# A change to a kernel

A Trainium2 kernel in Tile for eight cores. Each change is traced through the code before it is run; then its result is given, and at the end why.

## The inputs

From the reference program:

~~~python
D_MODEL = 2048
BATCH = 1
SEQ = 512
DEPTH = 1
D_MIX = D_MODEL
ROPE_THETA = 10000.0
RMS_EPS = 1e-6
NEG_INF = -1e30
TINY = 1e-30
Q_BLOCK = 128
WIDTH_A = D_MIX // 2
HEAD_DIM_A = 128
N_HEADS_A = WIDTH_A // HEAD_DIM_A
N_KV_A = 2
GROUP_A = N_HEADS_A // N_KV_A
KV_A = N_KV_A * HEAD_DIM_A
CMP_BLOCK = 32
CMP_STRIDE = 16
CMP_HIDDEN = 256
SEL_BLOCK = 64
SEL_TOPK = 16
SEL_Q_CHUNK = 32
WIN_A = 512
FORCE_SCORE = 1e4
WIDTH_B = D_MIX - WIDTH_A
HEAD_DIM_B = 64
N_HEADS_B = WIDTH_B // HEAD_DIM_B
N_KV_B = 2
GROUP_B = N_HEADS_B // N_KV_B
KV_B = N_KV_B * HEAD_DIM_B
WIN_B = 128
IN_SIZES = (WIDTH_A, KV_A, KV_A, KV_A, KV_A, KV_A, KV_A, WIDTH_A, 3 * N_HEADS_A,
            WIDTH_B, KV_B, KV_B, WIDTH_B)
D_IN = 2 * WIDTH_A + 6 * KV_A + 3 * N_HEADS_A + 2 * WIDTH_B + 2 * KV_B
kernel_name = 'nsa_swa_sink_hybrid_block'
_drawn_inputs = setup_float32
def setup_float32(seed: int = 0) -> dict:
    key = jax.random.key(0)
    ks = jax.random.split(key, 12)
    def nrm(k, shape, scale):
        return jax.random.normal(k, shape, jnp.float32) * scale
    flat_in = CMP_BLOCK * HEAD_DIM_A
    return {
        'x': nrm(ks[0], (BATCH, SEQ, D_MODEL), 1.0),
        'w_in': nrm(ks[1], (DEPTH, D_MODEL, D_IN), D_MODEL ** -0.5),
        'cmp_k_w1': nrm(ks[2], (DEPTH, flat_in, CMP_HIDDEN), flat_in ** -0.5),
        'cmp_k_w2': nrm(ks[3], (DEPTH, CMP_HIDDEN, HEAD_DIM_A), CMP_HIDDEN ** -0.5),
        'cmp_v_w1': nrm(ks[4], (DEPTH, flat_in, CMP_HIDDEN), flat_in ** -0.5),
        'cmp_v_w2': nrm(ks[5], (DEPTH, CMP_HIDDEN, HEAD_DIM_A), CMP_HIDDEN ** -0.5),
        'cmp_k_pos': nrm(ks[6], (DEPTH, CMP_BLOCK, HEAD_DIM_A), 0.1),
        'cmp_v_pos': nrm(ks[7], (DEPTH, CMP_BLOCK, HEAD_DIM_A), 0.1),
        'sinks': nrm(ks[8], (DEPTH, N_HEADS_B), 1.0),
        'w_out': nrm(ks[9], (DEPTH, D_MIX, D_MODEL), D_MIX ** -0.5),
        'norm_g': 1.0 + nrm(ks[10], (DEPTH, D_MODEL), 0.01),
        'final_g': 1.0 + nrm(ks[11], (D_MODEL,), 0.01),
    }
def setup_float32(seed=0):
    import zlib
    import numpy as np
    out = dict(_drawn_inputs(seed))
    spreads = {}
    factors = {'cmp_k_w1': 2.782,
     'cmp_k_w2': 2.803,
     'cmp_k_pos': 8.0,
     'cmp_v_pos': 12.824,
     'sinks': 36.586,
     'norm_g': 8.0,
     'final_g': 33.758}
    for name, (base, spread) in spreads.items():
        noise = np.random.default_rng([zlib.crc32(name.encode()), seed]).standard_normal(out[name].shape)
        drawn = base * np.exp(spread * noise) if base else spread * noise
        out[name] = __import__('jax').numpy.asarray(drawn.astype(out[name].dtype))
    for name, factor in factors.items():
        out[name] = (out[name] * factor).astype(out[name].dtype)
    return out
def setup_inputs():
    return {k: jnp.asarray(v).astype(jnp.bfloat16) for k, v in setup_float32(0).items()}
~~~

## The kernel

This version passes the check below.

~~~python
import contextlib
import numpy as np
import concourse.bass as bass
from concourse import mybir
from concourse.libnrt import PhysicalAddress, get_dma_mask_from_physical, logical_to_physical_core_id
bf = mybir.dt.bfloat16
fh = mybir.dt.float16
f32 = mybir.dt.float32
AF = mybir.ActivationFunctionType
OP = mybir.AluOpType
AX = mybir.AxisListType
RG = [list(range(8))]
NEG = -1e30
def input_shard_spec():
    a = ("core_a", "core_b", "hbm")
    return {
        "cmp_k_w1": (None, a, None),
        "cmp_v_w1": (None, a, None),
        "cmp_k_pos": (None, a, None),
        "cmp_v_pos": (None, a, None),
        "sinks": (None, ("core_a", "core_b")),
        "w_out": (None, None, a),
        "final_g": (a,),
    }
def _tables():
    import ml_dtypes
    tok = np.stack([np.r_[np.arange(0, 128), np.arange(384, 512)],
                    np.r_[np.arange(128, 256), np.arange(256, 384)]])
    inv128 = 10000.0 ** (-np.arange(0, 128, 2) / 128)
    inv64 = 10000.0 ** (-np.arange(0, 64, 2) / 64)
    a128 = np.concatenate([inv128, inv128])[:, None]
    a64 = np.concatenate([inv64] * 4)[:, None]
    tq = np.zeros((2, 128, 4, 256), np.float32)
    for th in range(2):
        t = tok[th][None, :]
        tq[th, :, 0] = np.cos(a128 * t)
        tq[th, :, 1] = np.sin(a128 * t) * np.where(np.arange(128) < 64, 1, -1)[:, None]
        tq[th, :, 2] = np.cos(a64 * t)
        tq[th, :, 3] = np.sin(a64 * t)
    ab = np.zeros((8, 128, 2), np.float32)
    ab[:, :, 0] = 1.0
    ab[2:4, :, 0] = 0.0
    ab[2:4, :, 1] = 1.0
    tkb = np.zeros((8, 128, 2, 2, 32), np.float32)
    tkb[:, :, 0] = 1.0
    for th in range(2):
        for s in range(2):
            t = tok[th][s * 128:(s + 1) * 128][:, None]
            tkb[6 + th, :, 0, s] = np.cos(t * inv64[None])
            tkb[6 + th, :, 1, s] = np.sin(t * inv64[None])
    cm = np.zeros((2, 128, 66), np.float32)
    for th in range(2):
        for s in range(2):
            c = np.arange(32)[None]
            ok = (c * 16 + 31 <= tok[th][s * 128:(s + 1) * 128][:, None]) & (c < 31)
            cm[th, :, s * 32:(s + 1) * 32] = np.where(ok, 0, NEG)
            cm[th, :, 64 + s] = ok.any(1)
    b16 = ml_dtypes.bfloat16
    return (tq.reshape(2, 128, 1024).astype(np.float16), ab, tkb.reshape(8, 128, 128).astype(np.float16), cm.astype(b16))
def kernel(tc, ins, outs):
    nc = tc.nc
    out = outs[0][0].rearrange("(n p) d -> n p d", p=128)
    x = ins["x"][0]
    w_in = ins["w_in"][0]
    tq_d, ab_d, tkb_d, cm_d = [nc.inline_tensor(a, name="ct%d" % n) for n, a in enumerate(_tables())]
    sp, pe, dve, act, pool = nc.sync, nc.tensor, nc.vector, nc.scalar, nc.gpsimd
    vpid = dve.partition_id()
    vg = vpid // 4
    vth = vpid % 2
    ppid = pe.partition_id()
    pth = ppid % 2
    qpid = pool.partition_id()
    qth = qpid % 2
    Dep, Cls, Rsn = mybir.DependencyInfo, mybir.DependencyClass, mybir.DependencyReason
    def nosync(a, b):
        return
    def after(a, b):
        tc.add_manual_dep(a.ins, b.ins.name, Dep(Cls.Sync, Rsn.DATA), reason="gate")
    ET = mybir.EngineType
    with tc.sbuf_pool(name="sb", bufs=1) as sb, tc.sbuf_pool(name="wk", bufs=2) as wk, \
            tc.psum_pool(name="ps", bufs=2) as ps, contextlib.ExitStack() as stack, \
            tc.manual_schedule(engines={ET.PE, ET.DVE, ET.Activation, ET.SP, ET.Pool}):
        def mm_bank(shape, dt=f32):
            return ps.tile(shape, dt, name="mm", tag="mm", bufs=2)
        def ss_bank(shape, dt=f32):
            return ps.tile(shape, dt, name="ss", tag="ss", bufs=2)
        def tt_bank():
            return ps.tile([128, 8, 128], fh, name="tt", tag="tt", bufs=2)
        def tt32_bank(shape):
            return ps.tile(shape, f32, name="tt32", tag="tt", bufs=2)
        cexp = sb.tile([128, 2], f32, name="cexp")
        dve.memset(cexp[:], -0.5)
        ep = sb.tile([128, 2, 8], f32, name="ep")
        dve.memset(ep[:], 1e-6 / 8)
        ep2 = sb.tile([128, 16], f32, name="ep2")
        dve.memset(ep2[:], 1e-6 / 16)
        junk = sb.tile([128, 8], f32, name="junk")
        idt = sb.tile([128, 128], fh, name="idt")
        pm = sb.tile([128, 128], fh, name="pm")
        idh, pm64 = idt[:], pm[:]
        act.activation(junk[:, 0:2], cexp[:], AF.Abs_reciprocal_sqrt)
        gr = sb.tile([16, 128], bf, name="gr")
        gr2 = sb.tile([8, 128], bf, name="gr2")
        pool.dma_start(out=gr[:], in_=ins["norm_g"][0].rearrange("(k p) -> k p", p=128))
        pool.memset(idh, 0.0)
        pool.affine_select(out=idh, in_=idh, compare_op=OP.not_equal, fill=1.0, base=0, pattern=[[-1, 128]], channel_multiplier=1)
        pool.dma_start(out=gr2[0:4], in_=ins["cmp_k_pos"][0])
        pool.dma_start(out=gr2[4:8], in_=ins["cmp_v_pos"][0])
        xt = sb.tile([128, 2, 2048], bf, name="xt", tag="xt", bufs=1)
        xrow = x.rearrange("(n p) d -> n p d", p=128)
        w4 = w_in.rearrange("(k p) n -> p k n", p=128)
        wkk = sb.tile([128, 16, 256], bf, name="wkk", tag="w", bufs=4)
        for arm in tc.SwitchCoreId([ET.SP], n=128):
            par = arm.logical % 2
            rk = arm.logical % 8
            ck = rk // 2 * 256 + rk // 6 * 256 + 1024
            for c in range(0, 2048, 512):
                sp.dma_start(out=xt[:, 0, c:c + 512], in_=xrow[par, :, c:c + 512])
            sp.dma_start(out=xt[:, 1, 0:1024], in_=xrow[3 - par, :, 0:1024])
            sp.dma_start(out=wkk[:, 0:4], in_=w4[:, 0:4, ck:ck + 256])
            sp.dma_start(out=wkk[:, 4:8], in_=w4[:, 4:8, ck:ck + 256])
            sp.dma_start(out=xt[:, 1, 1024:2048], in_=xrow[3 - par, :, 1024:2048])
            for k in range(8, 16, 4):
                sp.dma_start(out=wkk[:, k:k + 4], in_=w4[:, k:k + 4, ck:ck + 256])
        pid = sp.partition_id()
        ci = pid // 2
        th = pid % 2
        def load_w(name, col, parts=1, gate=None, tag="w", bufs=4):
            t = sb.tile([128, 16, 256], bf, name=name, tag=tag, bufs=bufs)
            n = 16 // parts
            for q in range(parts):
                load_part(t, col, q * n, (q + 1) * n, gate if q == 0 else None)
            return t
        def load_part(t, col, k0, k1, gate):
            d = sp.dma_start(out=t[:, k0:k1], in_=w4[:, k0:k1, bass.ds(col, 256)])
            if gate is not None:
                after(d, gate)
        i2 = pid // 4
        i3 = pid // 6
        cv = ci * 512 + i2 * 652 + i3 * 652 + 1792
        wv = sb.tile([128, 16, 256], bf, name="wv", tag="w", bufs=4)
        for q in range(2):
            load_part(wv, cv, 4 * q, 4 * q + 4, None)
        tq = sb.tile([128, 4, 256], fh, name="tq")
        tqv = tq_d.rearrange("v p f -> p v f")[:, bass.ds(th, 1), :].rearrange("p v (a b) -> p (v a) b", a=4)
        sp.dma_start(out=tq[:, 0:2], in_=tqv[:, 0:2])
        ab = sb.tile([128, 2], f32, name="ab")
        sp.dma_start(out=ab[:], in_=ab_d.rearrange("v p f -> p v f")[:, bass.ds(pid, 1), :].rearrange("p v f -> p (v f)"))
        for q in range(2, 4):
            load_part(wv, cv, 4 * q, 4 * q + 4, None)
        tkb = sb.tile([128, 2, 2, 32], fh, name="tkb")
        sp.dma_start(out=tkb[:], in_=tkb_d.rearrange("v p f -> p v f")[:, bass.ds(pid, 1), :].rearrange("p v (a b c) -> p (v a) b c", a=2, b=2))
        wqa = load_w("wqa", ci * 256, 2)
        w1 = sb.tile([128, 2, 4, 256], bf, name="w1")
        vr = sb.tile([128, 8, 2, 128], fh, name="vr")
        kr = sb.tile([128, 8, 256], fh, name="kr")
        hr = sb.tile([128, 8, 128], fh, name="hr")
        yr = [sb.tile([128, 8, 256], bf, name="yr%d" % s) for s in range(2)]
        yb = [sb.tile([128, 8, 256], bf, name="yb%d" % s) for s in range(2)]
        er = [sb.tile([128, 8, 130], f32, name="er%d" % t) for t in range(4)]
        cc = stack.enter_context(tc.collective(replica_groups=RG, shared_outs=[t[:] for t in (kr, vr, hr, *yr, *yb, *er)], sems=11))
        nsem = iter(cc.sems)
        def exchange(dst_ap, src_ap, dst, a2a=False):
            sem = next(nsem)
            if a2a:
                n = cc.remote_dma_broadcast_einops(dst_ap, src_ap, remote_sem=sem, rearrange="R p S f -> S p R f")
            else:
                n = cc.remote_dma_broadcast_einops(dst_ap, src_ap, remote_sem=sem, repeat="R p f -> S p R f")
            cc.wait_inc(sem, n, acquire=[dst[:]])
        wz_ = sb.tile([128, 512], fh, name="wz_")
        dve.memset(wz_[:], 0)
        KB = sb.tile([128, 2, 4, 128], fh, name="KB")
        VB = sb.tile([128, 2, 2, 2, 128], fh, name="VB")
        Pc = sb.tile([128, 4, 128], fh, name="Pc")
        hsv = sb.tile([128, 2, 128], fh, name="hsv")
        KC = sb.tile([128, 2, 2, 33, 4], fh, name="KC")
        mkA = sb.tile([128, 8, 256], fh, name="mkA")
        mkB = sb.tile([128, 8, 256], fh, name="mkB")
        mk = sb.tile([128, 6, 128], bf, name="mk")
        mk1 = sb.tile([128, 4, 128], bf, name="mk1")
        mk0 = sb.tile([128, 3, 256], bf, name="mk0")
        pool.memset(mkA[:, :, 128:256], 0)
        ones = sb.tile([128, 128], fh, name="ones")
        dve.memset(ones[:], 16.0)
        wrm = ps.tile([128, 512], f32, name="oA", tag="oA", bufs=1)
        def warm(n):
            for _ in range(n):
                pe.matmul(wrm[:], wz_[:, 0:128], wz_[:], start=True, stop=True)
        pe.matmul(wrm[:, 0:128], wz_[:, 0:128], wz_[:, bass.ds(pth * 128, 128)], start=True, stop=True)
        warm(1)
        ssq = sb.tile([128, 2, 8], f32, name="ssq")
        rst = sb.tile([128, 2], f32, name="rst")
        hT = sb.tile([128, 16, 2, 128], fh, name="hT")
        hR = sb.tile([128, 16, 2, 128], fh, name="hR")
        rB = sb.tile([128, 2, 128], fh, name="rB")
        gf = sb.tile([128, 16], f32, name="gf")
        pg = ss_bank([128, 16])
        jna = sb.tile([128, 768], bf, name="jna", tag="y0", bufs=1)
        def jn():
            return wk.tile([128, 512], bf, name="jn", bufs=3)
        def msq(s):
            ms = mss[s] = wk.tile([128, 1], f32, name="ms")
            dve.scalar_tensor_tensor(junk[:, 0:8], ssq[:, s], 1.0 / 2048, ep[:, 0], OP.mult, OP.add, accum_out=ms[:])
        def rsq(s):
            act.activation(rst[:, s:s + 1], mss[s][:], AF.Abs_reciprocal_sqrt)
        mss = {}
        def diag(s, eng):
            dg = wk.tile([128, 128], fh, name="dg")
            eng.tensor_scalar(dg[:], idh, rst[:, s:s + 1], None, OP.mult)
            dgs.append(dg)
        mkf = mk[:].rearrange("p a b -> p (a b)")
        def masks_a():
            pool.memset(mk[:, 1], NEG)
            pool.memset(mk[:, 2], 0)
            pool.memset(mk1[:], 0)
            for m in (0, 3, 5):
                pool.affine_select(out=mk[:, m], in_=mk[:, 2], compare_op=OP.is_ge, fill=NEG, base=0, pattern=[[-1, 128]], channel_multiplier=1)
            pool.affine_select(out=mk[:, 4], in_=mk[:, 2], compare_op=OP.is_ge, fill=NEG, base=-1, pattern=[[1, 128]], channel_multiplier=-1)
        def masks_b():
            pool.tensor_copy(mk1[:, 1], mkf[:, bass.ds(qth * 128, 128)])
            pool.tensor_copy(mk1[:, 3], mkf[:, bass.ds(qth * 128 + 256, 128)])
            pool.tensor_copy(mk0[:, 0], mkf[:, bass.ds(qth * 256, 256)])
            pool.tensor_copy(mk0[:, 1], mkf[:, bass.ds(qth * 512, 256)])
            pool.tensor_copy(mk0[:, 2], mkf[:, bass.ds(qth * 128 + 384, 256)])
        dgs = []
        dve.tensor_copy(junk[:, 2:4], wz_[:, bass.ds(vpid // 6, 2)])
        dve.tensor_copy(junk[:, 2:4], wz_[:, bass.ds(vg + vpid % 4, 2)])
        pool.tensor_copy(junk[:, 4:6], wz_[:, bass.ds(qth, 2)])
        pR = ps.tile([128, 3, 128], f32, name="pR", tag="oB", bufs=1)
        def spread(s, eng):
            pe.matmul(pR[:, s], ones[:], dgs[s][:], start=True, stop=True)
            eng(rB[:, s], pR[:, s])
        def norm(s, q, eng):
            eng.tensor_tensor(hT[:, 4 * q:4 * q + 4, s], hR[:, 4 * q:4 * q + 4, s], rB[:, s:s + 1].to_broadcast([128, 4, 128]), OP.mult)
        def sqd(s, a, b, j):
            dve.scalar_tensor_tensor(jn()[:, 0:b - a], xt[:, s, a:b], 1.0, xt[:, s, a:b], OP.mult, OP.mult, accum_out=ssq[:, s, j:j + 1])
        def sqa(s, a, b, j):
            act.activation(jn()[:, 0:b - a], xt[:, s, a:b], AF.Square, accum_out=ssq[:, s, j:j + 1])
        dve.memset(ssq[:], 0)
        sqp = wk.tile([128, 2, 512], bf, name="tz", bufs=2)
        sqp2 = wk.tile([128, 256], bf, name="tz", bufs=2)
        pT = {}
        def tgroup(s, q):
            p = pT[s, q] = ((ss_bank, mm_bank, tt32_bank, tt32_bank), (ss_bank, mm_bank, ss_bank, tt32_bank))[s][q]([128, 4, 128])
            for k in range(4):
                kk = q * 4 + k
                pe.matmul(p[:, k], xt[:, s, kk * 128:(kk + 1) * 128], idh, start=True, stop=True)
        def evac(s, q, on_dve, parts=1, mid=None):
            p = pT[s, q]
            if on_dve:
                n = 4 // parts
                for a in range(0, 4, n):
                    dve.tensor_tensor(hR[:, q * 4 + a:q * 4 + a + n, s], p[:, a:a + n], gf[:, q * 4 + a:q * 4 + a + n].unsqueeze(2).to_broadcast([128, n, 128]), OP.mult)
            else:
                for k in range(4):
                    kk = q * 4 + k
                    if k == 2 and mid:
                        mid()
                    act.activation(hR[:, kk, s], p[:, k], AF.Copy, scale=gf[:, kk:kk + 1])
        def kpart(k0, k1):
            for k in range(k0, k1):
                for c in range(2):
                    pe.matmul(pk[:, c], wkk[:, k, c * 128:(c + 1) * 128], hR[:, k].rearrange("p s t -> p (s t)"), start=False, stop=(k == 15 and c == 1))
        tgroup(0, 0)
        pe.matmul(pg[:], gr[:], idh[0:16, 0:16], start=True, stop=True)
        tgroup(0, 1)
        tgroup(0, 2)
        tgroup(0, 3)
        for q in range(4):
            sqd(0, q * 512, q * 512 + 256, 2 * q)
            sqa(0, q * 512 + 256, q * 512 + 512, 2 * q + 1)
            if q == 1:
                dve.tensor_scalar(gf[:], pg[:], 1.0 / 16, None, OP.mult)
        evac(0, 0, True, 2)
        msq(0)
        evac(0, 1, False, 1, lambda: rsq(0))
        for c in range(2):
            pool.tensor_tensor(sqp[:, c], xt[:, 1, c * 512:c * 512 + 512], xt[:, 1, c * 512:c * 512 + 512], OP.mult)
        pool.tensor_tensor(sqp2[:], xt[:, 1, 1024:1280], xt[:, 1, 1024:1280], OP.mult)
        tgroup(1, 0)
        tgroup(1, 1)
        evac(1, 0, True, 2)
        diag(0, dve)
        evac(0, 2, True)
        evac(1, 1, False)
        pk = ps.tile([128, 2, 256], f32, name="pk", tag="oA", bufs=1)
        def kslot(st, k0, k1):
            for k in range(k0, k1):
                for c in range(2):
                    pe.matmul(pk[:, c, st * 128:st * 128 + 128], wkk[:, k, c * 128:(c + 1) * 128], hR[:, k, st], start=(k == 0 and c == 0 and st == 0), stop=False)
        kslot(0, 0, 4)
        kslot(1, 0, 4)
        spread(0, act.copy)
        kslot(0, 4, 8)
        tgroup(1, 2)
        tgroup(1, 3)
        kslot(1, 4, 8)
        pe.matmul(pR[:, 2, 0:8], gr2[:], idh[0:8, 0:8], start=True, stop=True)
        evac(0, 3, False)
        for c in range(2):
            dve.tensor_scalar(jn()[:], sqp[:, c], 1.0, 0.0, OP.mult, OP.add, accum_out=ssq[:, 1, c:c + 1])
        evac(1, 2, True)
        evac(1, 3, True)
        for q in range(3):
            norm(0, q, pool)
        dve.tensor_scalar(jn()[:, 0:256], sqp2[:], 1.0, 0.0, OP.mult, OP.add, accum_out=ssq[:, 1, 2:3])
        act.activation(jna[:], xt[:, 1, 1280:2048], AF.Square, accum_out=ssq[:, 1, 3:4])
        kslot(0, 8, 12)
        kslot(1, 8, 12)
        msq(1)
        rsq(1)
        norm(0, 3, dve)
        diag(1, dve)
        kpart(12, 15)
        spread(1, act.copy)
        kpart(15, 16)
        def unit_chunk(p, w, c, k0, k1, last=None):
            m = None
            for k in range(k0, k1):
                m = pe.matmul(p[:, c], w[:, k, c * 128:(c + 1) * 128], hT[:, k].rearrange("p s t -> p (s t)"), start=(k == 0), stop=(k == 15))
                if k == 0 and last is not None:
                    nosync(m, last)
            return m
        def unit(w):
            p = mm_bank([128, 2, 256])
            unit_chunk(p, w, 1, 0, 16, unit_chunk(p, w, 0, 0, 16))
            return p
        def rope_raw(p, scale):
            raw = wk.tile([128, 512], fh, name="raw")
            act.activation(raw[:], p[:].rearrange("p c t -> p (c t)"), AF.Copy, scale=scale)
            return raw
        def rope_mul(raw, cos, sin):
            rv = raw[:].rearrange("p (c t) -> p c t", c=2)
            t1 = wk.tile([128, 2, 256], fh, name="t1")
            t2 = wk.tile([128, 2, 256], fh, name="t2")
            dve.tensor_tensor(t1[:], rv, cos.unsqueeze(1).to_broadcast([128, 2, 256]), OP.mult)
            dve.tensor_tensor(t2[:], rv, sin.unsqueeze(1).to_broadcast([128, 2, 256]), OP.mult)
            return t1, t2
        def rope_dve(p, cos, sin, dst):
            raw = wk.tile([128, 512], fh, name="raw")
            rv = raw[:].rearrange("p (c t) -> p c t", c=2)
            dve.tensor_tensor(rv, p[:], rB[:].rearrange("p s t -> p (s t)").unsqueeze(1).to_broadcast([128, 2, 256]), OP.mult)
            t1 = wk.tile([128, 2, 256], fh, name="t1")
            t2 = wk.tile([128, 2, 256], fh, name="t2")
            dve.tensor_tensor(t1[:], rv, cos.unsqueeze(1).to_broadcast([128, 2, 256]), OP.mult)
            for a, b in ((0, 64), (64, 0)):
                dve.tensor_tensor(t2[a:a + 64], rv[b:b + 64], sin[b:b + 64].unsqueeze(1).to_broadcast([64, 2, 256]), OP.mult)
            return dve.tensor_tensor(dst[:], t1[:], t2[:], OP.add)
        def rope_rot(t, pm, dst):
            pr = ss_bank([128, 512])
            pe.matmul(pr[:], idh, t[0][:].rearrange("p c t -> p (c t)"), start=True, stop=False)
            pe.matmul(pr[:], pm, t[1][:].rearrange("p c t -> p (c t)"), start=False, stop=True)
            return act.copy(dst[:].rearrange("p c t -> p (c t)"), pr[:])
        mineV = sb.tile([128, 2, 4, 2, 128], fh, name="mineV")
        mineK = sb.tile([128, 2, 256], fh, name="mineK")
        pv = mm_bank([128, 2, 256])
        def vpart(s, k0, k1):
            for k in range(k0, k1):
                pe.matmul(pv[:, s], hT[:, k, s], wv[:, k], start=(k == 0 and s == 0), stop=(k == 15 and s == 1))
        vpart(0, 0, 8)
        norm(1, 0, dve)
        norm(1, 1, dve)
        tk = sb.tile([128, 2, 256], fh, name="tk")
        pool.tensor_scalar(tk[:, 0], tq[:, 0], ab[:, 0:1], ab[:, 1:2], OP.mult, OP.add)
        pool.tensor_scalar(tk[:, 1], tq[:, 1], ab[:, 0:1], 1.0, OP.mult, OP.mult)
        norm(1, 2, pool)
        masks_a()
        rope_dve(pk, tk[:, 0], tk[:, 1], mineK)
        norm(1, 3, dve)
        vpart(1, 0, 8)
        for s in range(2):
            vpart(s, 8, 16)
        for d in range(2):
            gK = act.copy(mkA[:, 4 * d:4 * d + 4, 0:128].rearrange("p j (b l) -> p j b l", l=4), mineK[:].rearrange("p c t -> p (c t)").rearrange("p (b j l) -> p j b l", j=4, l=4))
        dve.tensor_copy(mkB[:].rearrange("p (g j) t -> p g j t", g=2), mineK[:].unsqueeze(2).to_broadcast([128, 2, 4, 256]))
        act.activation(junk[:, 0:2], ep[:, 0, 0:2], AF.Tanh)
        semK = next(nsem)
        for arm in tc.SwitchCoreId([ET.Pool], n=256):
            nK = cc.remote_dma_broadcast_einops(kr[:], (mkB if arm.logical % 8 > 3 else mkA)[:], remote_sem=semK, rearrange="R p S f -> S p R f")
        cc.wait_inc(semK, nK, acquire=[kr[:]])
        wqb = sb.tile([128, 16, 256], bf, name="wqb", tag="w", bufs=4)
        for q in range(4):
            load_part(wqb, ci * 256 + 3608, 4 * q, 4 * q + 4, gK if q == 1 else None)
        masks_b()
        pv4 = pv[:].rearrange("p s (b d) -> p s b d", d=64)
        pvc = pv[:, :, 0:128].rearrange("p s (c d) -> p s c d", d=32)
        mvf = mineV[:, :, 0].rearrange("p g s (a d) -> p s g a d", d=64)
        tc_ = sb.tile([128, 2, 4, 32], f32, name="tc_")
        ts_ = sb.tile([128, 2, 4, 32], f32, name="ts_")
        rb = sb.tile([128, 2, 6, 32], fh, name="rb")
        dve.tensor_tensor(tc_[:], pvc, tkb[:, 0].unsqueeze(2).to_broadcast([128, 2, 4, 32]), OP.mult)
        dve.tensor_tensor(ts_[:], pvc, tkb[:, 1].unsqueeze(2).to_broadcast([128, 2, 4, 32]), OP.mult)
        act.copy(mvf[:, :, 1, 1], pv4[:, :, 3])
        act.copy(rb[:, :, 4:6].rearrange("p s c d -> p s (c d)"), pv4[:, :, 2])
        vf = vpid // 6
        rbf = rb[:].rearrange("p s c d -> p s (c d)")
        dve.tensor_tensor(rb[:, :, 0:4:2], tc_[:, :, 0:4:2], ts_[:, :, 1:4:2], OP.subtract)
        dve.tensor_tensor(rb[:, :, 1:4:2], tc_[:, :, 1:4:2], ts_[:, :, 0:4:2], OP.add)
        act.copy(mvf[:, :, 0, 0], rb[:, :, 0:2].rearrange("p s c d -> p s (c d)"))
        dve.tensor_copy(mvf[:, :, 0, 1], rbf[:, :, bass.ds(vf * 64 + 64, 64)])
        dve.tensor_copy(mvf[:, :, 1, 0], rbf[:, :, bass.ds(128 - vf * 64, 64)])
        mv8 = mineV[:].rearrange("p g j s f -> p g j (s f)")
        gV = dve.tensor_copy(mv8[:, :, 1:4], mv8[:, :, 0:1].to_broadcast([128, 2, 3, 256]))
        exchange(vr[:].rearrange("p r s f -> p r (s f)"), mv8.rearrange("p g j f -> p (g j) f"), vr, True)
        for kv, n in enumerate(("cmp_k_w1", "cmp_v_w1")):
            d = sp.dma_start(out=w1[:, kv], in_=ins[n][0].rearrange("(l d) h -> d l h", d=128))
            if not kv:
                after(d, gV)
        pool.memset(KB[:], 0)
        pool.memset(VB[:], 0)
        pool.memset(Pc[:], 0)
        pool.memset(hsv[:], 0)
        pool.memset(pm64, 0)
        pmv = pm64.rearrange("p (a b c) -> p a b c", a=2, b=2)
        for b in range(2):
            pool.affine_select(out=pmv[:, :, b], in_=pmv[:, :, b], compare_op=OP.not_equal, fill=2.0 * b - 1.0, base=32 * b - 32, pattern=[[-64, 2], [-1, 32]], channel_multiplier=1)
        for t in range(3):
            pool.memset(er[t][:], 0)
        sp.dma_start(out=tq[:, 2:4], in_=tqv[:, 2:4])
        snk = sb.tile([128, 4], bf, name="snk")
        sp.dma_start(out=snk[:], in_=ins["sinks"][0:1, :].to_broadcast([128, 4]))
        krv = kr[:, :, 0:128].rearrange("p (i h) f -> p i h f", h=2)
        KCt = KC[:, :, :, 0:32].rearrange("p i g (t x) l -> p i g t (x l)", x=8)
        tsl = [slice(0, 4, 3), slice(1, 3)]
        mlr = sb.tile([128, 2, 4, 2, 32], fh, name="mlr")
        SA, SB = 128 ** -0.5, 0.125
        qa = sb.tile([128, 2, 256], fh, name="qa")
        def qa_head(c, p, k0, k1):
            for k in range(k0, k1):
                pe.matmul(p[:], wqa[:, k, c * 128:(c + 1) * 128], hT[:, k].rearrange("p s t -> p (s t)"), start=(k == 0), stop=(k == 15))
        def qa_raw(c, p):
            raw = wk.tile([128, 256], fh, name="qraw")
            act.activation(raw[:], p[:], AF.Copy, scale=SA)
            return raw
        def qa_rope(c, raw):
            t1 = wk.tile([128, 256], fh, name="qt1")
            t2 = wk.tile([128, 256], fh, name="qt2")
            dve.tensor_tensor(t1[:], raw[:], tq[:, 0], OP.mult)
            for a, b in ((0, 64), (64, 0)):
                dve.tensor_tensor(t2[a:a + 64], raw[b:b + 64], tq[b:b + 64, 1], OP.mult)
            dve.tensor_tensor(qa[:, c], t1[:], t2[:], OP.add)
        pq = [mm_bank([128, 256]), ss_bank([128, 256])]
        qa_head(0, pq[0], 0, 8)
        qa_head(1, pq[1], 0, 8)
        qa_head(0, pq[0], 8, 16)
        qr0 = qa_raw(0, pq[0])
        qa_head(1, pq[1], 8, 16)
        qr1 = qa_raw(1, pq[1])
        qa_rope(0, qr0)
        for kv in range(2):
            for h in range(2):
                dve.tensor_copy(KCt[:, kv, :, tsl[h]], krv[:, kv, h].rearrange("p (g s x) -> p g s x", g=2, s=2))
        qb = sb.tile([128, 2, 256], fh, name="qb")
        pqb = mm_bank([128, 2, 256])
        unit_chunk(pqb, wqb, 0, 0, 6)
        wza = sb.tile([128, 16, 256], bf, name="wza", tag="w", bufs=4)
        load_part(wza, ci * 256 + 2560, 0, 8, None)
        load_part(wza, ci * 256 + 2560, 8, 12, None)
        nm = sb.tile([128, 2, 2, 2], f32, name="nm")
        sums = sb.tile([128, 2, 2, 2], f32, name="sums")
        sc = sb.tile([128, 2, 2, 2], f32, name="sc")
        PA = [sb.tile([128, 2, 2, 256], fh, name="PA0"), sb.tile([128, 2, 2, 512], fh, name="PA1")]
        qsl = [slice(0, 128), slice(128, 256)]
        sp1 = {}
        def neg_masked(p, mask, init, acc):
            t = wk.tile([128, 512], f32, name="st", bufs=5)[:, 0:p.shape[-1]]
            dve.tensor_tensor_reduce(out=t, in0=p, in1=mask, scale=-1.0, scalar=init, op0=OP.add, op1=OP.min, accum_out=acc)
            return t
        def s1a(h, br):
            p = ss_bank([128, 4, 128])
            pe.matmul(p[:].rearrange("p (r s) x -> p r (s x)", r=2), qa[:, h, qsl[1]], kr[:, 4 + 2 * br:6 + 2 * br], start=True, stop=True)
            sp1[h, br] = neg_masked(p[:].rearrange("p a b -> p (a b)"), mk1[:].rearrange("p a b -> p (a b)"), 3e38, nm[:, 1, h, br:br + 1])
        def e1a(h, br):
            act.activation(PA[1][:, h, br], sp1[h, br], AF.Exp, bias=nm[:, 1, h, br:br + 1], scale=-1.0, accum_out=sums[:, 1, h, br:br + 1])
        def s0a_mm(h):
            p = ss_bank([128, 2, 256])
            for br in range(2):
                pe.matmul(p[:, br].rearrange("p (r x) -> p r x", r=2), qa[:, h, qsl[0]], kr[:, 4 + 2 * br:6 + 2 * br, 0:128], start=True, stop=True)
            return p
        def s0a(h, between=(), p=None):
            p = s0a_mm(h) if p is None else p
            ts = []
            for br in range(2):
                ts.append(neg_masked(p[:, br], mk0[:, 0], 3e38, nm[:, 0, h, br:br + 1]))
                for f in between[br:br + 1]:
                    f()
            for br in range(2):
                act.activation(PA[0][:, h, br], ts[br], AF.Exp, bias=nm[:, 0, h, br:br + 1], scale=-1.0, accum_out=sums[:, 0, h, br:br + 1])
        PB = [sb.tile([128, 4, 256], fh, name="PB%d" % s) for s in range(2)]
        nmb = sb.tile([128, 2, 4], f32, name="nmb")
        smb = sb.tile([128, 2, 4], f32, name="smb")
        es = sb.tile([128, 2, 4], f32, name="es")
        KBf = KB[:].rearrange("p e a b -> p e (a b)")
        spb = {}
        def sB(s, pr_, between=()):
            pb = ss_bank([128, 2, 256])
            for e in range(2):
                hh = 2 * pr_ + e
                if s == 0:
                    pe.matmul(pb[:, e].rearrange("p (r x) -> p r x", r=2), qb[:, pr_, qsl[0]], KB[:, e, 0:4:2], start=True, stop=True)
                else:
                    pe.matmul(pb[:, e, 0:128], qb[:, pr_, qsl[1]], KBf[:, e, bass.ds(pth * 128 + 128, 128)], start=True, stop=True)
                    pe.matmul(pb[:, e, 128:256], qb[:, pr_, qsl[1]], KB[:, e, 3], start=True, stop=True)
            for e in range(2):
                hh = 2 * pr_ + e
                spb[s, hh] = neg_masked(pb[:, e], mk0[:, 1 + s], nsk[:, hh:hh + 1], nmb[:, s, hh:hh + 1])
                for f in between[e:e + 1]:
                    f()
        def eB(s, pr_):
            for e in range(2):
                hh = 2 * pr_ + e
                act.activation(PB[s][:, hh], spb[s, hh], AF.Exp, bias=nmb[:, s, hh:hh + 1], scale=-1.0, accum_out=smb[:, s, hh:hh + 1])
        def sB_sink(s):
            dve.tensor_tensor(es[:, s], nmb[:, s], nsk[:], OP.subtract)
            act.activation(es[:, s], es[:, s], AF.Exp)
        def p_mini_a(s, hs):
            todo = [lambda: dve.tensor_scalar(sc[:, s, hs], sums[:, s, hs], 1e-30, None, OP.max),
                    lambda: dve.reciprocal(sc[:, s, hs], sc[:, s, hs]),
                    lambda: dve.tensor_tensor(sc[:, s, hs], sc[:, s, hs], gth[:, s, hs, 1:3], OP.mult)]
            return todo
        def p_mul_a(s, hs, e):
            for h in range(hs.start, hs.stop):
                for br in range(2):
                    e.tensor_scalar(PA[s][:, h, br], PA[s][:, h, br], sc[:, s, h, br:br + 1], 1.0, OP.mult, OP.mult)
        def p_scale_a(s, hs, e=dve):
            for f in p_mini_a(s, hs):
                f()
            p_mul_a(s, hs, e)
        rb16 = sb.tile([128, 2, 4], fh, name="rb16")
        def b_inv(s):
            dve.scalar_tensor_tensor(smb[:, s], smb[:, s], 1e-30, es[:, s], OP.max, OP.add)
            with nc.allow_low_precision(reason="probabilities are fp16"):
                dve.reciprocal(rb16[:, s], smb[:, s])
            pool.tensor_copy(rbx[:, s], rb16[:, s].unsqueeze(2).to_broadcast([128, 4, 64]))
        rbx = sb.tile([128, 2, 4, 64], fh, name="rbx")
        Rp = {}
        def b_spread(s):
            Rp[s] = ss_bank([128, 2, 128])
            for pr_ in range(2):
                pe.matmul(Rp[s][:, pr_], rbx[:, s, 2 * pr_:2 * pr_ + 2].rearrange("p a b -> p (a b)"), idh, start=True, stop=True)
        def b_fold(s):
            dve.scalar_tensor_tensor(zs[s][:, 2:4], Rp[s][:], 0.5, zs[s][:, 2:4], OP.mult, OP.mult)
        PAT = [sb.tile([128, 8, 128], fh, name="PAT0"), sb.tile([128, 2, 8, 128], fh, name="PAT1")]
        PBT = [sb.tile([128, 8, 128], fh, name="PBT%d" % s) for s in range(2)]
        PcT = sb.tile([128, 4, 128], fh, name="PcT")
        def t1a(h, eng):
            pt = tt_bank()
            for br in range(2):
                for b in range(4):
                    pe.transpose(pt[:, br * 4 + b], PA[1][:, h, br, b * 128:(b + 1) * 128], idh)
            eng(PAT[1][:, h], pt[:])
        def t0a(eng):
            pt = tt_bank()
            for h in range(2):
                for br in range(2):
                    for b in range(2):
                        pe.transpose(pt[:, h * 4 + br * 2 + b], PA[0][:, h, br, b * 128:(b + 1) * 128], idh)
            eng(PAT[0][:], pt[:])
        def tB(s, eng):
            pt = tt_bank()
            for hh in range(4):
                for b in range(2):
                    pe.transpose(pt[:, hh * 2 + b], PB[s][:, hh, b * 128:(b + 1) * 128], idh)
            if eng is None:
                return pt
            eng(PBT[s][:], pt[:])
        o, ob = [None, None], [None, None]
        def pvA(s, h):
            prs = []
            for br in range(2):
                for b in range(4 if s else 2):
                    prs.append((vr[:, 2 * br + b // 2, b % 2] if s else vr[:, 2 * br + b, 0], PAT[1][:, h, br * 4 + b] if s else PAT[0][:, h * 4 + br * 2 + b]))
            prs.append((vc[:], PcT[:, s * 2 + h]))
            for j, (l, r) in enumerate(prs):
                pe.matmul(o[s][:, h], l, r, start=(j == 0), stop=(j == len(prs) - 1))
        def pvB(s, pr_):
            for j in range(4):
                pe.matmul(ob[s][:, 2 + pr_], VB[:, j // 2, s, j % 2], PBT[s][:, (2 * pr_ + j // 2) * 2 + j % 2], start=(j == 0), stop=(j == 3))
        pz = [None, None]
        zs = [sb.tile([128, 4, 128], bf, name="zs%d" % s) for s in range(2)]
        def zpair(s, k0):
            if k0 == 0:
                pz[s] = [mm_bank([128, 4, 128])] * 4
            for c in range(2):
                for k in range(k0, k0 + 8):
                    pe.matmul(pz[s][c][:, c], wza[:, k, c * 128:c * 128 + 128], hT[:, k, s], start=(k == 0 and c == 0), stop=(k == 15 and c == 1))
        def zc(s, c):
            if c == 0:
                pz[s] = [mm_bank([128, 4, 128])] * 4
            if s == 0 and c == 2:
                pz[s] = pz[s][:2] + [mm_bank([128, 4, 128])] * 2
            w = wza if c < 2 else wzb
            for k in range(16):
                pe.matmul(pz[s][c][:, c], w[:, k, (c % 2) * 128:(c % 2) * 128 + 128], hT[:, k, s], start=(k == 0), stop=(k == 15))
        tzs = {}
        def zmul(s, c0, c1):
            dve.scalar_tensor_tensor(zs[s][:, c0:c1], tzs[s][:, c0:c1], 1.0, pz[s][c0][:, c0:c1], OP.add, OP.mult)
        def zfin(s, c0, c1, mul=True):
            tz = tzs[s] = wk.tile([128, 4, 128], f32, name="tz", bufs=2)
            act.activation(tz[:, c0:c1], pz[s][c0][:, c0:c1], AF.Tanh, scale=0.5)
            if mul:
                zmul(s, c0, c1)
        y = [sb.tile([128, 4, 128], bf, name="y%d" % s, tag="y%d" % s, bufs=1) for s in range(2)]
        def ymul(s, c0, c1, dst):
            dve.tensor_tensor(y[s][:, c0:c1], (ob if c0 else o)[s][:, c0:c1], zs[s][:, c0:c1], OP.mult)
            exchange(dst[:], y[s][:, c0:c1].rearrange("p a b -> p (a b)"), dst)
        qa_rope(1, qr1)
        s1a(0, 0)
        e1a(0, 0)
        s1a(0, 1)
        e1a(0, 1)
        unit_chunk(pqb, wqb, 0, 6, 15)
        for kv in range(2):
            dve.tensor_copy(mlr[:, kv, :, :, 31], pR[:, 2, 4 * kv:4 * kv + 4].unsqueeze(2).to_broadcast([128, 4, 2]))
        for kv in range(2):
            for g in range(2):
                src = KC[:, kv, g, bass.ds(vg, 31)].rearrange("p c l -> p l c")
                dve.tensor_copy(mlr[:, kv, :, g, 0:31], src)
        gt = sb.tile([128, 2, 2, 3], f32, name="gt")
        vrf = vr[:].rearrange("p r s f -> p (r s f)")
        for s in range(2):
            dve.tensor_copy(gt[:, s].rearrange("p a b -> p (a b)"), vrf[:, bass.ds((vpid % 2) * 256 + ((vpid % 4) // 2) * 6 - vg * 116 + (1024 + 116 + s * 128), 6)])
        kbr = sb.tile([128, 4, 2, 64], fh, name="kbr")
        dve.tensor_copy(kbr[:], vr[:, 6:8].rearrange("p r s f -> p (r s) f")[:, :, 0:64].unsqueeze(2).to_broadcast([128, 4, 2, 64]))
        gth = sb.tile([128, 2, 2, 3], f32, name="gth")
        act.activation(gth[:], gt[:], AF.Tanh, scale=0.5)
        nsk = sb.tile([128, 4], f32, name="nsk")
        pool.tensor_scalar(nsk[:], snk[:], -1.0, None, OP.mult)
        pool.tensor_scalar(gth[:], gth[:], 1.0, 0.25, OP.add, OP.mult)
        s1a(1, 0)
        e1a(1, 0)
        unit_chunk(pqb, wqb, 0, 15, 16)
        unit_chunk(pqb, wqb, 1, 0, 4)
        s1a(1, 1)
        unit_chunk(pqb, wqb, 1, 4, 8)
        pkb = tt_bank()
        for t in range(4):
            pe.transpose(pkb[:, t], kbr[:, t].rearrange("p a b -> p (a b)"), idh)
        ph = ps.tile([128, 4, 64], f32, name="ph", tag="oB", bufs=1)
        for kv in range(2):
            for ht in range(2):
                for l in range(4):
                    pe.matmul(ph[:, kv * 2 + ht], w1[:, kv, l, ht * 128:(ht + 1) * 128], mlr[:, kv, l].rearrange("p a b -> p (a b)"), start=(l == 0), stop=(l == 3))
        mineH = sb.tile([128, 2, 4, 128], fh, name="mineH")
        for g in range(2):
            if g:
                load_part(wza, ci * 256 + 2560, 12, 16, gH)
            gH = act.copy(mineH[:, g].rearrange("p j (a b) -> p j a b", b=32), ph[:, :, g * 32:g * 32 + 32].unsqueeze(1).to_broadcast([128, 4, 4, 32]))
        exchange(hr[:], mineH[:].rearrange("p g j f -> p (g j) f"), hr, True)
        pool.memset(er[3][:], 0)
        wzb = load_w("wzb", ci * 256 + 4888, 2, gate=gH, tag="xt", bufs=1)
        cm = sb.tile([128, 66], bf, name="cm")
        sp.dma_start(out=cm[:], in_=cm_d.rearrange("v p f -> p v f")[:, bass.ds(th, 1), :].rearrange("p v f -> p (v f)"))
        w2 = sb.tile([128, 2, 2, 128], bf, name="w2")
        for kv, n in enumerate(("cmp_k_w2", "cmp_v_w2")):
            sp.dma_start(out=w2[:, kv], in_=ins[n][0].rearrange("(t p) d -> p t d", p=128))
        wo = sb.tile([128, 16, 256], bf, name="wo", tag="w", bufs=4)
        sp.dma_start(out=wo[:], in_=ins["w_out"][0].rearrange("(k p) n -> p k n", p=128))
        xres = sb.tile([128, 4, 256], bf, name="xres")
        sp.dma_start(out=xres[:], in_=x.rearrange("(n p) d -> p n d", p=128)[:, :, bass.ds(pid * 256, 256)])
        fg = sb.tile([128, 256], bf, name="fg")
        sp.dma_start(out=fg[:], in_=ins["final_g"][None, :].to_broadcast([128, 256]))
        h4 = sb.tile([128, 6, 128], f32, name="h4")
        hsum = sb.tile([128, 4, 32], f32, name="hsum")
        hb = sb.tile([128, 4, 32], f32, name="hb")
        pool.tensor_tensor(h4[:, 0:4], hr[:, 0:4], hr[:, 4:8], OP.add)
        pool.tensor_tensor(h4[:, 4:6], h4[:, 0:2], h4[:, 2:4], OP.add)
        pool.tensor_tensor(hsum[:].rearrange("p a b -> p (a b)"), h4[:, 4], h4[:, 5], OP.add)
        pool.tensor_tensor(hb[:], hsum[:], hsum[:, :, 31:32].to_broadcast([128, 4, 32]), OP.add)
        p_scale_a(1, slice(0, 1))
        dve.tensor_copy(KB[64:128, 1], pkb[64:128, 0:4])
        unit_chunk(pqb, wqb, 1, 8, 16)
        e1a(1, 1)
        qraw = rope_raw(pqb, SB)
        s0a(0)
        rt = rope_mul(qraw, tq[:, 2], tq[:, 3])
        act.copy(KB[0:64, 0], pkb[0:64, 0:4])
        t1a(0, dve.tensor_copy)
        zpair(1, 0)
        ps0 = s0a_mm(1)
        rope_rot(rt, pm64, qb)
        mini = p_mini_a(1, slice(1, 2))
        mini[0]()
        s0a(1, mini[1:], ps0)
        p_mul_a(1, slice(1, 2), pool)
        zpair(1, 8)
        sB(1, 0)
        eB(1, 0)
        htn = sb.tile([128, 4, 32], f32, name="htn")
        act.activation(htn[:], hb[:], AF.Tanh, scale=0.5)
        hsk = sb.tile([128, 2, 32], fh, name="hsk")
        pool.tensor_scalar(htn[:], htn[:], 0.5, 0.5, OP.mult, OP.add)
        pool.tensor_tensor(hsk[:], htn[:, 0:2], hb[:, 0:2], OP.mult)
        pool.tensor_tensor(hsv[:, :, 0:31], htn[:, 2:4, 0:31], hb[:, 2:4, 0:31], OP.mult)
        pool.tensor_tensor(gth[:, :, :, 0], gth[:, :, :, 0], cm[:, 64:66].unsqueeze(2).to_broadcast([128, 2, 2]), OP.mult)
        mini = p_mini_a(0, slice(0, 2))
        mini[0]()
        sB(1, 1, mini[1:])
        p_mul_a(0, slice(0, 2), pool)
        zc(0, 0)
        eB(1, 1)
        sB(0, 0)
        sB_sink(1)
        eB(0, 0)
        t1a(1, dve.tensor_copy)
        for e in range(2):
            pool.tensor_copy(VB[:, e, 0, :, e * 64:e * 64 + 64], vr[:, 6:8, 0, 64:128])
            pool.tensor_copy(VB[:, e, 1, 0, e * 64:e * 64 + 64], vrf[:, bass.ds(qth * 128 + (6 * 256 + 128 + 64), 64)])
            pool.tensor_copy(VB[:, e, 1, 1, e * 64:e * 64 + 64], vr[:, 7, 1, 64:128])
        zc(1, 2)
        pkc = ps.tile([128, 160], f32, name="pkc", tag="oB", bufs=1)
        for ht in range(2):
            pe.matmul(pkc[:, 0:32], w2[:, 0, ht], hsk[:, ht], start=(ht == 0), stop=(ht == 1))
        for ht in range(2):
            pe.matmul(pkc[:, 32:160], hsv[:, ht], w2[:, 1, ht], start=(ht == 0), stop=(ht == 1))
        kvc = sb.tile([128, 160], fh, name="kvc")
        dve.tensor_copy(kvc[:], pkc[:])
        kc, vc = kvc[:, 0:32], kvc[:, 32:160]
        sB(0, 1)
        ptb = tB(1, None)
        pcs = ps.tile([128, 4, 32], f32, name="pcs", tag="oA", bufs=1)
        for s in range(2):
            for h in range(2):
                pe.matmul(pcs[:, s * 2 + h], qa[:, h, qsl[s]], kc[:], start=True, stop=False)
                pe.matmul(pcs[:, s * 2 + h], idh, cm[:, s * 32:s * 32 + 32], start=False, stop=True)
        nmc = sb.tile([128, 4], f32, name="nmc")
        smc = sb.tile([128, 4], f32, name="smc")
        dve.tensor_reduce(nmc[:], pcs[:], AX.X, OP.max, negate=True)
        for j in range(4):
            act.activation(Pc[:, j, 0:32], pcs[:, j], AF.Exp, bias=nmc[:, j:j + 1], accum_out=smc[:, j:j + 1])
        b_inv(1)
        sB_sink(0)
        dve.tensor_copy(PBT[1][:], ptb[:])
        dve.tensor_scalar(smc[:], smc[:], 1e-30, None, OP.max)
        dve.reciprocal(smc[:], smc[:])
        dve.tensor_tensor(smc[:], smc[:], gth[:, :, :, 0].rearrange("p a b -> p (a b)"), OP.mult)
        dve.tensor_tensor(Pc[:, :, 0:32], Pc[:, :, 0:32], smc[:].unsqueeze(2).to_broadcast([128, 4, 32]), OP.mult)
        zc(1, 3)
        zfin(1, 0, 4, False)
        eB(0, 1)
        t0a(act.copy)
        zc(0, 1)
        zmul(1, 0, 4)
        b_spread(1)
        pt = tt_bank()
        for j in range(4):
            pe.transpose(pt[:, j], Pc[:, j], idh)
        dve.tensor_copy(PcT[:], pt[:, 0:4])
        ob[1] = ps.tile([128, 4, 128], f32, name="ob1", tag="oB", bufs=1)
        o[1] = ps.tile([128, 4, 128], f32, name="o1", tag="oA", bufs=1)
        pvB(1, 0)
        pvB(1, 1)
        pvA(1, 0)
        pvA(1, 1)
        b_fold(1)
        ymul(1, 2, 4, yb[1])
        tB(0, act.copy)
        b_inv(0)
        ymul(1, 0, 2, yr[1])
        zc(0, 2)
        zfin(0, 0, 2)
        b_spread(0)
        o[0] = ps.tile([128, 4, 128], f32, name="o0", tag="oB", bufs=1)
        pvA(0, 0)
        pvA(0, 1)
        ymul(0, 0, 2, yr[0])
        zc(0, 3)
        ob[0] = ps.tile([128, 4, 128], f32, name="ob0", tag="oA", bufs=1)
        pvB(0, 0)
        pvB(0, 1)
        zfin(0, 2, 4)
        b_fold(0)
        ymul(0, 2, 4, yb[0])
        def oproj_last(t, mid):
            for c, (a, b) in enumerate(((0, 192), (192, 256))):
                p = (mm_bank, ss_bank)[c]([128, b - a])
                pe.matmul(p[:], idh, xres[:, t, a:b], start=True, stop=False)
                for part in range(2):
                    for j in range(8):
                        q, i = j // 4, j % 4
                        pe.matmul(p[:], (yb if part else yr)[0][:, 2 * i + t, q * 128:q * 128 + 128], wo[:, part * 8 + 2 * i + q, a:b],
                                  start=False, stop=(part == 1 and j == 7))
                if not c:
                    mid()
                jk = wk.tile([128, 192], bf, name="jkh", bufs=2)
                act.activation(jk[:, 0:b - a], p[:], AF.Square, accum_out=er[t][:, 0, 128 + c:129 + c])
                dve.tensor_tensor(er[t][:, 0, a // 2:b // 2].bitcast(bf), p[:], fg[:, a:b], OP.mult)
        def fin_mine(t, p, mid=None):
            rs = wk.tile([128, 256], f32, name="rs", bufs=2)
            dve.tensor_tensor(rs[:], p[:], xres[:, t], OP.add)
            jk = wk.tile([128, 256], bf, name="jk", bufs=2)
            act.activation(jk[:], rs[:], AF.Square, accum_out=er[t][:, 0, 128:129])
            if mid:
                mid()
            dve.tensor_tensor(er[t][:, 0, 0:128].bitcast(bf), rs[:], fg[:], OP.mult)
        def gather0(t):
            sem = next(nsem)
            for arm in tc.SwitchCoreId([ET.Pool], n=256):
                r, base = arm.logical % 8, arm.logical - arm.logical % 8
                par = arm.node_id_4 & 1
                phys = [logical_to_physical_core_id(base + q, par, trn_type="TRN2") for q in range(8)]
                masks = [get_dma_mask_from_physical(q, phys[0]) for q in phys]
                pa = PhysicalAddress.from_phys(phys[0], node_id=arm.node_id_4)
                if r:
                    cc.remote_dma(er[t][:, r], er[t][:, 0], remote_sem=sem, pid=pa.pnc, routing_id=pa.rid, dma_engine_mask=masks[r])
                else:
                    cc.wait_inc(sem, sum(bin(m).count("1") for m in masks[1:]), acquire=[er[t][:]])
        frs, obs, obw = {}, {}, {}
        def fin_a(t):
            fs = wk.tile([128, 1], f32, name="fs")
            jf = wk.tile([128, 8, 2], f32, name="jf")
            dve.scalar_tensor_tensor(jf[:], er[t][:, :, 128:130], 1.0 / 2048, ep2[:].rearrange("p (a b) -> p a b", b=2), OP.mult, OP.add, accum_out=fs[:])
            fr = frs[t] = sb.tile([128, 1], f32, name="fr%d" % t)
            act.activation(fr[:], fs[:], AF.Abs_reciprocal_sqrt)
        def fin_b(t, q, n):
            if t % 2 not in obw:
                obw[t % 2] = sb.tile([128, 2, 8, 256], bf, name="obw%d" % (t % 2), tag="w", bufs=4)
            ob = obs[t] = obw[t % 2][:, t // 2]
            dve.tensor_scalar(ob[:, q:q + n], er[t][:, q:q + n, 0:128].bitcast(bf), frs[t][:], None, OP.mult)
        def fin_c(t, cuts=(0, 4, 8)):
            for arm in tc.SwitchCoreId([ET.SP], n=256):
                if arm.logical % 8 == 0:
                    for a, b in zip(cuts, cuts[1:]):
                        sp.dma_start(out=out[t][:, a * 256:b * 256], in_=obs[t][:, a:b].rearrange("p r f -> p (r f)"))
        pt4 = {}
        def oproj(t, part):
            sl, th_ = (1, 0 if t == 3 else 1) if t > 1 else (0, t)
            first = part == (1 if sl else 0)
            if first:
                pt4[t] = (ss_bank, tt32_bank, mm_bank, ss_bank)[t]([128, 256])
            for j in range(8):
                c, i = j // 4, j % 4
                pe.matmul(pt4[t][:], (yb if part else yr)[sl][:, 2 * i + th_, c * 128:c * 128 + 128], wo[:, part * 8 + 2 * i + c],
                          start=(first and j == 0), stop=(not first and j == 7))
        act.activation(junk[:, 0:2], ep[:, 0, 0:2], AF.Abs_reciprocal_sqrt)
        oproj(3, 1)
        oproj(3, 0)
        fin_mine(3, pt4[3])
        gather0(3)
        oproj(2, 1)
        oproj(2, 0)
        fin_mine(2, pt4[2])
        gather0(2)
        oproj(0, 0)
        oproj(0, 1)
        fin_a(3)
        fin_b(3, 0, 4)
        fin_mine(0, pt4[0])
        gather0(0)
        fin_b(3, 4, 4)
        fin_c(3)
        fin_a(2)
        oproj_last(1, lambda: fin_b(2, 0, 4))
        gather0(1)
        fin_b(2, 4, 4)
        fin_c(2)
        fin_a(0)
        fin_b(0, 0, 4)
        fin_b(0, 4, 4)
        fin_c(0)
        fin_a(1)
        fin_b(1, 0, 2)
        act.activation(obs[1][:, 7], er[1][:, 7, 0:128].bitcast(bf), AF.Copy, scale=frs[1][:])
        fin_b(1, 2, 2)
        fin_b(1, 4, 3)
        fin_c(1, (0, 2, 4, 8))
~~~

## The check

Each version is built for the chip and then run in the instruction-level simulator with its race detector on. The run must end, and the outputs must be finite and agree with the reference within bounds. A version can fail by a data race, a semaphore race, a deadlock, NaN or inf, wrong values, a read of memory that it has not written, or a refusal by the build. The simulator fills memory that was never written with NaN and refuses most reads of bytes that still belong to an earlier tile. Tile gives a tile its slot at its first write; tiles of one tag take their slots in the order in which the code first writes them, while other ready work may be reordered; a deadlock over slots is found when the kernel is built.

## Change 1, to the kernel above

~~~diff
--- before.py
+++ after.py
@@ -169,7 +169,7 @@
             cc.wait_inc(sem, n, acquire=[dst[:]])
         wz_ = sb.tile([128, 512], fh, name="wz_")
         dve.memset(wz_[:], 0)
-        KB = sb.tile([128, 2, 4, 128], fh, name="KB")
+        KB = sb.tile([128, 5, 128], fh, name="KB")
         VB = sb.tile([128, 2, 2, 2, 128], fh, name="VB")
         Pc = sb.tile([128, 4, 128], fh, name="Pc")
         hsv = sb.tile([128, 2, 128], fh, name="hsv")
@@ -292,10 +292,10 @@
         kslot(1, 0, 4)
         spread(0, act.copy)
         kslot(0, 4, 8)
+        kslot(1, 4, 6)
         tgroup(1, 2)
         tgroup(1, 3)
-        kslot(1, 4, 8)
-        pe.matmul(pR[:, 2, 0:8], gr2[:], idh[0:8, 0:8], start=True, stop=True)
+        kslot(1, 6, 8)
         evac(0, 3, False)
         for c in range(2):
             dve.tensor_scalar(jn()[:], sqp[:, c], 1.0, 0.0, OP.mult, OP.add, accum_out=ssq[:, 1, c:c + 1])
@@ -406,7 +406,6 @@
             d = sp.dma_start(out=w1[:, kv], in_=ins[n][0].rearrange("(l d) h -> d l h", d=128))
             if not kv:
                 after(d, gV)
-        pool.memset(KB[:], 0)
         pool.memset(VB[:], 0)
         pool.memset(Pc[:], 0)
         pool.memset(hsv[:], 0)
@@ -490,20 +489,18 @@
         nmb = sb.tile([128, 2, 4], f32, name="nmb")
         smb = sb.tile([128, 2, 4], f32, name="smb")
         es = sb.tile([128, 2, 4], f32, name="es")
-        KBf = KB[:].rearrange("p e a b -> p e (a b)")
         spb = {}
         def sB(s, pr_, between=()):
-            pb = ss_bank([128, 2, 256])
+            pb = [ss_bank([128, 256]) for _ in range(2)]
+            for e in range(2):
+                if s == 0:
+                    pe.matmul(pb[e][:].rearrange("p (r x) -> p r x", r=2), qb[e * 64:e * 64 + 64, pr_, qsl[0]], KB[e * 64:e * 64 + 64, 0:4:2], start=True, stop=True)
+                else:
+                    pe.matmul(pb[e][:, 0:128], qb[e * 64:e * 64 + 64, pr_, qsl[1]], KB[e * 64:e * 64 + 64, 4], start=True, stop=True)
+                    pe.matmul(pb[e][:, 128:256], qb[e * 64:e * 64 + 64, pr_, qsl[1]], KB[e * 64:e * 64 + 64, 3], start=True, stop=True)
             for e in range(2):
                 hh = 2 * pr_ + e
-                if s == 0:
-                    pe.matmul(pb[:, e].rearrange("p (r x) -> p r x", r=2), qb[:, pr_, qsl[0]], KB[:, e, 0:4:2], start=True, stop=True)
-                else:
-                    pe.matmul(pb[:, e, 0:128], qb[:, pr_, qsl[1]], KBf[:, e, bass.ds(pth * 128 + 128, 128)], start=True, stop=True)
-                    pe.matmul(pb[:, e, 128:256], qb[:, pr_, qsl[1]], KB[:, e, 3], start=True, stop=True)
-            for e in range(2):
-                hh = 2 * pr_ + e
-                spb[s, hh] = neg_masked(pb[:, e], mk0[:, 1 + s], nsk[:, hh:hh + 1], nmb[:, s, hh:hh + 1])
+                spb[s, hh] = neg_masked(pb[e][:], mk0[:, 1 + s], nsk[:, hh:hh + 1], nmb[:, s, hh:hh + 1])
                 for f in between[e:e + 1]:
                     f()
         def eB(s, pr_):
@@ -581,8 +578,8 @@
         def zpair(s, k0):
             if k0 == 0:
                 pz[s] = [mm_bank([128, 4, 128])] * 4
-            for c in range(2):
-                for k in range(k0, k0 + 8):
+            for c, h in ((0, 0), (1, 0), (0, 4), (1, 4)):
+                for k in range(k0 + h, k0 + h + 4):
                     pe.matmul(pz[s][c][:, c], wza[:, k, c * 128:c * 128 + 128], hT[:, k, s], start=(k == 0 and c == 0), stop=(k == 15 and c == 1))
         def zc(s, c):
             if c == 0:
@@ -610,6 +607,7 @@
         s1a(0, 1)
         e1a(0, 1)
         unit_chunk(pqb, wqb, 0, 6, 15)
+        pe.matmul(pR[:, 2, 0:8], gr2[:], idh[0:8, 0:8], start=True, stop=True)
         for kv in range(2):
             dve.tensor_copy(mlr[:, kv, :, :, 31], pR[:, 2, 4 * kv:4 * kv + 4].unsqueeze(2).to_broadcast([128, 4, 2]))
         for kv in range(2):
@@ -668,13 +666,13 @@
         pool.tensor_tensor(hsum[:].rearrange("p a b -> p (a b)"), h4[:, 4], h4[:, 5], OP.add)
         pool.tensor_tensor(hb[:], hsum[:], hsum[:, :, 31:32].to_broadcast([128, 4, 32]), OP.add)
         p_scale_a(1, slice(0, 1))
-        dve.tensor_copy(KB[64:128, 1], pkb[64:128, 0:4])
+        dve.tensor_copy(KB[:, 0:4], pkb[:, 0:4])
+        dve.tensor_copy(KB[:, 4], pkb[:].rearrange("p a b -> p (a b)")[:, bass.ds(vth * 128 + 128, 128)])
         unit_chunk(pqb, wqb, 1, 8, 16)
         e1a(1, 1)
         qraw = rope_raw(pqb, SB)
         s0a(0)
         rt = rope_mul(qraw, tq[:, 2], tq[:, 3])
-        act.copy(KB[0:64, 0], pkb[0:64, 0:4])
         t1a(0, dve.tensor_copy)
         zpair(1, 0)
         ps0 = s0a_mm(1)
~~~

### Trace

1. The hunks, in the diff's order.
 - `KB` becomes [128, 5, 128] fp16, from [128, 2, 4, 128].
 - `kslot(1, 4, 8)` is split into (4, 6) before `tgroup(1, 2)` and (6, 8) after `tgroup(1, 3)`. The `gr2` matmul into `pR[:, 2, 0:8]` (tag oB) leaves this place.
 - The memset of `KB` goes.
 - `KBf` goes. `sB` takes two `ss` tiles [128, 256] and uses 64-row operands for e = 0, 1.
 - `zpair` orders its 16 matmuls in groups of four k per chunk.
 - The `gr2` matmul reappears after `unit_chunk(pqb, wqb, 0, 6, 15)`.
 - Two DVE copies fill `KB[:, 0:4]` and `KB[:, 4]`. The half-height DVE and ACT copies go.

2. Who writes `KB` before its reads, now that the memset is gone? `KB[:, 0:4]` takes `pkb[:, 0:4]` on all 128 partitions, and `KB[:, 4]` takes 128 columns on all 128. Five blocks of five are written. The readers are only the `sB` matmuls, later in the code and on PE, so Tile's dependency on the two DVE copies covers them. No byte relies on the lost zeros.

3. Does the duplicated layout hold the right keys? `kbr` broadcasts the 64 key columns over a size-2 axis, and `pe.transpose(pkb[:, t], kbr[:, t] as "(a b)")` puts the key's 64 dims on rows 0–63 and again on 64–127. Previously block e = 0 held rows 0–63 with zeros below, and e = 1 held rows 64–127 with zeros above. A contraction over 128 rows with half of them zero equals one over the live half: rows 64e to 64e+63 of `qb` against the same rows of `KB`. The sums agree.

4. Is the dynamic block right? The old read was `KBf[:, e, ds(pth * 128 + 128, 128)]`, block 1 + pth. The new copy reads flattened `pkb` at vth·128 + 128: columns 128–255 or 256–383, block 1 or 2. `pkb` has 1024 columns, of which 0–511 are written, so this stays inside. `vth = vpid % 2` and `pth = ppid % 2` come from the same core id. DVE reads PSUM fp16 at an even byte offset and writes SBUF, which the Trainium skill's PSUM page allows (reads of any dtype at element alignment).

5. Shapes in `sB`. For s = 0, lhsT is `qb[64e:64e+64, pr_, 0:128]`, [64, 128]; rhs `KB[.., 0:4:2]` is [64, 2, 128]; out is [128, 2, 128]. For s = 1, two matmuls have rhs [64, 128] from blocks 4 and 3, into columns 0–127 and 128–255. Both operands start at partition 0 or 64, which are legal row positions. `pb[e][:]` has last dimension 256, as the mask `mk0[:, 1 + s]` has, so `neg_masked` is unchanged in shape.

6. Do the row tiles collide in PSUM? The TensorE and PSUM pages of the Trainium skill say that matmuls of different row tiles may overlap and must not write one bank at the same time. Here e = 0 (rows 0–63) writes `pb[0]` and e = 1 (rows 64–127) writes `pb[1]`: separate tiles, hence separate banks. In s = 1, both writes to one bank use the same row tile. When a bank later passes to the other row tile, the DVE read of the previous tile stands between. The hazard is closed by the list of two `ss_bank` tiles.

7. Can two `ss` slots per `sB` deadlock? First writes run: `s0a(0)`'s p, `ps0`, `pr` in `rope_rot`, then `sB(1, 0)`'s pair. `pr` takes the slot freed by `s0a(0)`'s two DVE reads. The pair `pb[0]`, `pb[1]` needs the slots of `ps0`, read by `s0a(1, mini[1:], ps0)`, and of `pr`, read by `act.copy(dst...)`. Both reads are written above `sB(1, 0)`.
 `sB(1, 1)` waits on the two `neg_masked` of `sB(1, 0)`; `sB(0, 0)` on those of `sB(1, 1)`; `sB(0, 1)` on `sB(0, 0)`; `b_spread(1)` on `sB(0, 1)`. Each wait points to earlier code, and those DVE reads need `st` slots (5) released by earlier Exps: two each, with `eB(1, 1)` placed before `sB(0, 0)`. No cycle forms. PSUM still holds 2+2+2+1+1 = 8 banks.

8. `pkb`'s tt slot: both readers are now DVE copies before `s0a(0)`, so `t1a(0)` and the next tt tile get it no later than before. The copies need only the transposes, issued before `ph`.

9. `kslot(1, 4, 6)` reads `hR` k = 4, 5 for s = 1, written by `evac(1, 1, False)`, which is coded before `spread(0, act.copy)`. The trips 4, 5, then 6, 7 cover 4–8 exactly once. Start occurs only at k = 0, c = 0, st = 0, so the accumulation in `pk` is intact. `tgroup(1, 2)` and (1, 3) write other banks and wait on earlier evacuations.

10. The moved `gr2` matmul: does its flag or its slot hurt? It has start=True, which clears bits of `pR`'s bank but no data; `spread(1)`'s product was whole in one matmul and is read by `act.copy` into `rB`, with the later write ordered behind it within the tile. Its reader `mlr[:, kv, :, :, 31]` follows immediately on DVE. `ph`, the next oB tile, is first written after these reads. Before it, `unit_chunk(.., 6, 15)` needs `wqb`, whose load is gated on `gK` only. No later event is awaited.

11. `zpair(1, 0)`: c0 k0–3, c1 k0–3, c0 k4–7, c1 k4–7; `zpair(1, 8)`: c0 8–11, c1 8–11, c0 12–15, c1 12–15. The single start at c0 k0 clears the bank; c1 k0 comes four matmuls later without start, finds its columns' bits clear and overwrites. The last matmul carries stop. `zc(1, 2)` starts afterwards, when columns 0–1 are complete. All 32 products occur once.

12. Weighing: the riskiest new access is the pair of 64-row matmuls for e = 0 and e = 1 running side by side; `pb = [ss_bank([128, 256]) for _ in range(2)]` gives each its own bank, and every slot wait points backwards. The fully written `KB` replaces the zero padding. No fault was found, and the forecast is that the version passes.

Verdict before the run: it passes the check (chance of passing: 88 in 100).

### Result

The version passed the check.

## Why change 1 passed

A near version read memory that it had not written, or went out of bounds:

~~~text
concourse.bass_interp.WorkerFailure: Worker process crashed during simulation: 1 (exit code 1), 2 (exit code 1), 3 (exit code 1), 4 (exit code 1), 5 (exit code 1), 6 (exit code 1), 7 (exit code 1), 8 (exit code 1)
Worker 1 raised RuntimeError: Attempt to read data for psum tensor pR_1473 (id: 3) accessed memory that's uninitialized
(The other workers' errors are in this exception's `raised`, and on stderr.)
~~~

From that version to this one (the hunks that bear on the fault; one other is left out):

~~~diff
--- before.py
+++ after.py
@@ -609,4 +608,5 @@
         e1a(0, 1)
         unit_chunk(pqb, wqb, 0, 6, 15)
+        pe.matmul(pR[:, 2, 0:8], gr2[:], idh[0:8, 0:8], start=True, stop=True)
         for kv in range(2):
             dve.tensor_copy(mlr[:, kv, :, :, 31], pR[:, 2, 4 * kv:4 * kv + 4].unsqueeze(2).to_broadcast([128, 4, 2]))
@@ -626,5 +626,4 @@
         pool.tensor_scalar(nsk[:], snk[:], -1.0, None, OP.mult)
         pool.tensor_scalar(gth[:], gth[:], 1.0, 0.25, OP.add, OP.mult)
-        pe.matmul(pR[:, 2, 0:8], gr2[:], idh[0:8, 0:8], start=True, stop=True)
         s1a(1, 0)
         e1a(1, 0)
~~~

The moved `gr2` matmul is the access that could most easily have broken. `pR[:, 2, 0:8]` has one writer, `pe.matmul(pR[:, 2, 0:8], gr2[:], idh[0:8, 0:8], start=True, stop=True)`, and its reader is the `mlr[:, kv, :, :, 31]` copy of `pR[:, 2, 4 * kv:4 * kv + 4]`. The two `spread` calls write only `pR[:, 0]` and `pR[:, 1]`. The near version issued the writer after the `gth` scaling, below the two copies (one per `kv`, four columns each), so the first of them read columns nobody had written. That matches the message, which names a psum tensor `pR_1473` as uninitialized; the reading instruction is not named, but the only other reads of `pR` are those in `spread`, and each stands right after the matmul that writes its columns, so the read is this copy. The rule is from the message and the check: a read like this one needs an earlier write in the code, because Tile orders accesses to the same bytes as the code writes them. This version puts the matmul directly above the copies.

The other risk is the 64-row matmuls in `sB`. By the Trainium skill, different row tiles must not write one PSUM bank at once; `pb = [ss_bank([128, 256]) for _ in range(2)]` gives e = 0 and e = 1 separate banks. The dropped `KB` memset is harmless: the two DVE copies fill all five blocks on 128 partitions. Whether the chip collides otherwise is not run here.

The trace in hindsight. The forecast was right. Step 10 covers the place where the near version failed: it finds the reader right after the moved matmul and `ph` written only after the reads. Step 6 closes the row-tile hazard by the two tiles, and steps 2 and 4 close the removed memset. The pass settles in the simulator that the build accepts the 64-row operands, the two-slot `ss` order and the dynamic slice of `pkb`. It settles nothing about timing on the chip.

To carry over. When a matmul that fills part of a PSUM tile is moved later, check that it still stands in the code above the first read of those columns; when full-height matmuls are split into row tiles, check that each row tile writes its own bank.
